# A change to a kernel

A Trainium2 kernel in raw Bass. Each change is traced through the code before it is run; then its result is given, and at the end why.

## The inputs

From the reference program:

~~~python
D_MODEL = 1024
BATCH = 1
SEQ = 512
DEPTH = 1
DEC_BATCH = 1
DEC_SEQ = 64
PAST_LEN = 512
CHUNK = 64
WINDOW = 128
WIN_CHUNKS = WINDOW // CHUNK
ATTN_HEADS = 8
ATTN_KV_HEADS = 2
ATTN_GROUP = ATTN_HEADS // ATTN_KV_HEADS
ATTN_HEAD_DIM = 64
RET_HEADS = 4
RET_KEY_DIM = 128
RET_VALUE_DIM = 256
RET_ROPE_BASE = 10000.0
FFN_HIDDEN = ((8 * D_MODEL + 3 * 256 - 1) // (3 * 256)) * 256
PLE_DIM = 256
NORM_EPS = 1e-6
GN_EPS = 1e-5
IN_SIZES = (ATTN_HEADS * ATTN_HEAD_DIM, ATTN_KV_HEADS * ATTN_HEAD_DIM, ATTN_KV_HEADS * ATTN_HEAD_DIM,
            RET_HEADS * RET_KEY_DIM, RET_HEADS * RET_KEY_DIM, RET_HEADS * RET_VALUE_DIM,
            RET_HEADS * RET_VALUE_DIM, D_MODEL, D_MODEL)
D_IN = sum(IN_SIZES)
kernel_name = 'swa_sink_retention_hybrid_stream_step'
_drawn_inputs = setup_inputs
def setup_inputs(seed: int = 0) -> dict:
    key = jax.random.key(seed)
    ks = jax.random.split(key, 24)
    f32 = jnp.float32
    n_win = min(WINDOW, PAST_LEN)
    def nrm(k, shape, scale):
        return jax.random.normal(k, shape, f32) * scale
    def gain(k):
        return 1.0 + nrm(k, (DEPTH, D_MODEL), 0.01)
    return {
        'x_prompt': nrm(ks[0], (BATCH, SEQ, D_MODEL), 1.0),
        'x_sample': nrm(ks[1], (DEC_BATCH, DEC_SEQ, D_MODEL), 1.0),
        'p_prompt': nrm(ks[2], (DEPTH, BATCH, SEQ, PLE_DIM), 1.0),
        'p_sample': nrm(ks[3], (DEPTH, DEC_BATCH, DEC_SEQ, PLE_DIM), 1.0),
        'cache_attn_k': nrm(ks[4], (DEPTH, DEC_BATCH, n_win, ATTN_KV_HEADS, ATTN_HEAD_DIM), 1.0),
        'cache_attn_v': nrm(ks[5], (DEPTH, DEC_BATCH, n_win, ATTN_KV_HEADS, ATTN_HEAD_DIM), 1.0),
        'state_ret': nrm(ks[6], (DEPTH, DEC_BATCH, RET_HEADS, RET_KEY_DIM, RET_VALUE_DIM), 0.5),
        'g_mix_pre': gain(ks[7]),
        'w_in': nrm(ks[8], (DEPTH, D_MODEL, D_IN), D_MODEL ** -0.5),
        'attn_sinks': nrm(ks[9], (DEPTH, ATTN_HEADS), 1.0),
        'w_branch_attn': nrm(ks[10], (DEPTH, ATTN_HEADS * ATTN_HEAD_DIM, D_MODEL), (ATTN_HEADS * ATTN_HEAD_DIM) ** -0.5),
        'w_branch_ret': nrm(ks[11], (DEPTH, RET_HEADS * RET_VALUE_DIM, D_MODEL), (RET_HEADS * RET_VALUE_DIM) ** -0.5),
        'w_out': nrm(ks[12], (DEPTH, D_MODEL, D_MODEL), D_MODEL ** -0.5),
        'g_mix_post': gain(ks[13]),
        'g_ffn_pre': gain(ks[14]),
        'w_ffn_gate': nrm(ks[15], (DEPTH, D_MODEL, FFN_HIDDEN), D_MODEL ** -0.5),
        'w_ffn_up': nrm(ks[16], (DEPTH, D_MODEL, FFN_HIDDEN), D_MODEL ** -0.5),
        'w_ffn_down': nrm(ks[17], (DEPTH, FFN_HIDDEN, D_MODEL), FFN_HIDDEN ** -0.5),
        'g_ffn_post': gain(ks[18]),
        'w_ple_proj': nrm(ks[19], (DEPTH, PLE_DIM, D_MODEL), PLE_DIM ** -0.5),
        'w_ple_gate': nrm(ks[20], (DEPTH, D_MODEL, D_MODEL), D_MODEL ** -0.5),
    }
def setup_inputs(seed=0):
    import zlib
    import numpy as np
    out = dict(_drawn_inputs(seed))
    spreads = {}
    factors = {'g_mix_pre': 3.462,
     'attn_sinks': 8.0,
     'g_mix_post': 6.909,
     'g_ffn_pre': 7.156,
     'g_ffn_post': 8.0}
    for name, (base, spread) in spreads.items():
        noise = np.random.default_rng([zlib.crc32(name.encode()), seed]).standard_normal(out[name].shape)
        drawn = base * np.exp(spread * noise) if base else spread * noise
        out[name] = __import__('jax').numpy.asarray(drawn.astype(out[name].dtype))
    for name, factor in factors.items():
        out[name] = (out[name] * factor).astype(out[name].dtype)
    return out
~~~

## The kernel

This version passes the check below. Parts that the changes do not touch are left out, as marked.

~~~python
from contextlib import ExitStack
import numpy as np
import concourse.bass as bass
from concourse import mybir
F32 = mybir.dt.float32
F32R = mybir.dt.float32r
ALU = mybir.AluOpType
ACT = mybir.ActivationFunctionType
P = 128
D = 1024
SEQ, DEC = 512, 64
ROWS = SEQ + DEC
HALF = ROWS // 2
PADROWS = ROWS + 64
RT = PADROWS // P
KD = D // P
HEADS, KV, HD = 8, 2, 64
GROUP = HEADS // KV
KW = 2 * P
RH, RK, RV = 4, 128, 256
EV = RV // P
# ... lines 22 to 44 left out
T_ID = 0
# ... lines 46 to 85 left out
def span(start, size):
    return slice(start, start + size) if isinstance(start, int) else bass.ds(start, size)
def wait(eng, sem, value):
    if not (isinstance(value, int) and value <= 0):
        eng.wait_ge(sem, value)
PLACES = [
    [("att", "A", 0), ("ret", "A", 0)],
    [("att", "N", 0)],
    [("ret", "B", 0), ("ret", "A", 1), ("ret", "N", 0)],
    [("att", "B", 0), ("ret", "C", 0)],
    [("att", "C", 0), ("ret", "B", 1), ("ret", "A", 2), ("ret", "N", 1)],
    [("ret", "C", 1), ("att", "A", 1)],
    [("ret", "B", 2), ("ret", "A", 3), ("ret", "N", 2)],
    [("ret", "C", 2), ("att", "N", 1)],
    [("att", "B", 1), ("ret", "B", 3), ("ret", "A", 4), ("ret", "N", 3)],
    [("ret", "C", 3), ("att", "C", 1)],
    [("ret", "B", 4), ("ret", "N", 4), ("v", None, 0)],
    [("ret", "C", 4), ("v", None, 1)],
]
# ... lines 105 to 110 stand in the diff
    if isinstance(b, int) and b == RH:
        return DEC, 0, P + DEC, {0: P, 1: DEC}
    return P, 0, KW, {0: P, 1: P}
GROUPS = (range(0, 8), range(8, 15), range(15, 22))
PLAIN = 3
QUART = KD // 2 * P
HT, HP = 3, HALF // 3
# ... lines 118 to 122 left out
def group_of(i):
    return next(g for g, tiles in enumerate(GROUPS) if i in tiles)
def down_tiles(n):
    return len(GROUPS[n // KD])
def event_order():
    def both(kind, cs):
# ... lines 129 to 134 left out
    for g, tiles in enumerate(GROUPS):
# ... lines 136 to 142 left out
    for g, tiles in enumerate(GROUPS):
# ... lines 144 to 150 left out
def weight_places():
# ... lines 152 to 154 left out
    for n, u in enumerate(use_order()):
# ... lines 156 to 161 left out
        size = 1 if u[0] == "prod" else 2
# ... lines 163 to 184 left out
RAW, LOADS, RAW_FREED = raw_places()
def bank_turns():
    bank, turn = {}, {}
# ... lines 188 to 201 left out
        bank[e], turn[e] = b, used[b]
# ... lines 203 to 212 left out
S_STEP = {PS1: 0, PS2: 1, PS4: 2, PS3: 3}
def encoder_layer(nc, x_p, x_s, p_p, p_s, cache_k, cache_v, state_in, g_mix_pre, w_in, sinks_in,
                  w_ba, w_br, w_out, g_mix_post, g_ffn_pre, w_fg, w_fu, w_fd, g_ffn_post, w_pp, w_pg,
                  table_in, scratch, y_p, y_s, k_p, v_p, r_p, k_s, v_s, r_s):
    with ExitStack() as ctx:
        base = (nc.sbuf_base + 63) // 64 * 64
        cursor = [base]
        def place(name, shape, dt=F32, at=None):
            size = int(np.prod(shape[1:])) * 4
# ... lines 222 to 230 left out
        ident = tab[:, T_ID:T_ID + P]
# ... lines 232 to 241 left out
        zt = place("zt", [P, 2, ROWS])
# ... lines 243 to 259 left out
        o_ret = place("o_ret", [P, KD, ROWS], at=c_at)
# ... lines 261 to 279 left out
        prob = place("prob", [P, GROUP, KW])
        prob_t = place("prob_t", [P, 2, GROUP * P])
# ... lines 282 to 287 left out
        vr = place("vr", [P, 2, RT, RV])
        gr = place("gr", [P, 2, EV, ROWS])
# ... lines 290 to 293 left out
        o_norm = place("o_norm", [P, 2, RV])
# ... lines 295 to 329 left out
        yt = place("yt", [P, 2, HALF])
        y_row = place("y_row", [P, 4, HT, P])
# ... lines 332 to 348 left out
        kept = place("kept", [P, 4, HALF], at=kept_at)
        up = place("up", [P, ROWS], at=sq_at)
        mb = place("mb", [P, ROWS], at=e_at + slab)
        assert e_at + slab + ROWS * 4 <= split_at
# ... lines 353 to 360 stand in the diff
        x_in = [sem(f"x_in{q}") for q in range(QUARTERS)]
        p_in = sem("p_in")
        cache_in = sem("cache_in")
        loaded = [sem(f"loaded{s}") for s in range(4)]
# ... lines 365 to 380 left out
        v_t, v_rows = sem("v_t"), sem("v_rows")
        sg_ready, g_ready = sem("sg_ready"), sem("g_ready")
        att_staged, cache_staged, att_score, att_top, att_exp, att_den, att_prob, att_t = (
            sem("att_staged"), sem("cache_staged"), sem("att_score"), sem("att_top"), sem("att_exp"), sem("att_den"),
            sem("att_prob"), sem("att_t"))
        att_t0, att_t1, att_pv, att_out = sem("att_t0"), sem("att_t1"), sem("att_pv"), sem("att_out")
        ret_kst, ret_qd, ret_A, ret_sd, ret_kd = (
            sem("ret_kst"), sem("ret_qd"), sem("ret_A"), sem("ret_sd"), sem("ret_kd"))
        ret_B, ret_state, ret_mom, ret_grstd, ret_norm, ret_C, ret_gated = (
            sem("ret_B"), sem("ret_state"), sem("ret_mom"), sem("ret_grstd"), sem("ret_norm"),
            sem("ret_C"), sem("ret_gated"))
        state_in_s, state_p_out, state_s_out = sem("state_in_s"), sem("state_p_out"), sem("state_s_out")
# ... lines 393 to 405 left out
        y_ready, y_t, y_rows = sem("y_ready"), sem("y_t"), sem("y_rows")
# ... lines 407 to 410 left out
        CREDIT = 1
# ... lines 412 to 423 left out
        side = [small[:, 1024 + 512 * h:1536 + 512 * h] for h in range(2)]
# ... lines 425 to 434 left out
        def gate_raw(c):
            if c < 4:
                return raw_of(RAW[("gate", c)])
            s = QUARTER[("gate", c)] // 2
            return (wlo_raw if s < 2 else wlo2_raw)[:, s % 2, :]
        def gate_high(c):
            return gate_hi[c // 2][:, c % 2, :] if c < 4 else hi_of(QUARTER[("gate", c)])
        def gate_low(c):
            if c < 4:
                s = RAW[("gate", c)]
                return (raw_lo if s < 2 else raw2_lo)[:, s % 2, :]
            return lo_of(QUARTER[("gate", c)])
        def t_full(t):
# ... lines 448 to 453 stand in the diff
            def load(vs, parts):
                v, s = vs
                wait(sp, lo_ready, 2 * v + s - 1)
                assert len(parts) == 2
                for dst, src in parts:
                    sp.dma_start(dst, src).then_inc(loaded[s], 16)
            def columns(vs, view, col, k0=0, ks=KD):
                first = (ks + 1) // 2
                s = vs[1]
                slot = raw[:, s, :].rearrange("p (k n) -> p k n", n=P)
                load(vs, [(slot[:, 0:first, :], view[:, k0:k0 + first, span(col, P)]),
                          (slot[:, first:ks, :], view[:, k0 + first:k0 + ks, span(col, P)])])
            def q_columns(vs, j):
                slot = raw[:, vs[1], :].rearrange("p (k n) -> p k n", n=P)
                load(vs, [(slot[:, :, 0:HD], wi[:, :, span(C_QA + HD * j, HD)]),
                          (slot[:, :, HD:P], wi[:, :, span(C_QA + HD * (j + GROUP), HD)])])
# ... lines 470 to 472 left out
            def x_quarter(q):
# ... lines 474 to 476 left out
                sp.dma_start(x_row[0:DEC, RT - 1, cols], x_s[0][:, cols]).then_inc(x_in[q], 16)
# ... lines 478 to 501 left out
            def load_two(u, view, col, k0=0, ks=KD):
# ... lines 503 to 508 left out
                first = (ks + 1) // 2
# ... lines 510 to 548 left out
        def _(pe):
            def products(s, a, ks, rhs_h, rhs_l, first, last, tile_at):
                ins = None
                for n, k in enumerate(ks):
                    at = tile_at(k)
                    for m, (w, x) in enumerate(((whi, rhs_h), (whi, rhs_l), (wlo, rhs_h))):
                        for hf in range(2):
                            ins = nc.tensor.matmul(
# ... lines 557 to 559 left out
            def run_unit(vs, wa, rhs, ks=KD, k0=0, first=True, last=True, ready=None,
# ... lines 561 to 566 left out
                if between is not None:
                    for part in (range(ks // 2), range(ks // 2, ks)):
                        ins = products(s, a, part, lambda k: rh_[:, k, :], lambda k: rl_[:, k, :],
# ... lines 570 to 572 left out
                elif ready is None:
                    ins = products(s, a, range(ks), lambda k: rh_[:, k0 + k, :], lambda k: rl_[:, k0 + k, :],
                                   first, last, lambda k: k * P)
                else:
                    for k in range(ks):
                        ready(k0 + k)
                        ins = products(s, a, [k], lambda k: rh_[:, k0 + k, :], lambda k: rl_[:, k0 + k, :],
                                       first and k == 0, last and k == ks - 1, lambda k: k * P)
                ins.then_inc(unit_done, 1)
            def run_pair(units, jobs, rhs, ready, lag, before=None, tail=None):
                for step in range(KD + lag):
                    for n, k in ((0, step), (1, step - lag)):
# ... lines 585 to 594 left out
                        ins = products(s, a, [k], lambda k: rhs[0][:, k, :], lambda k: rhs[1][:, k, :],
# ... lines 596 to 600 left out
            def row_factor(n):
                pe.wait_ge(rstd_ready, n + 1)
                for r in range(RT):
                    size = P if r < RT - 1 else DEC
                    ins = nc.tensor.matmul(small[:, r * P:r * P + size], rstd[0:size, r:r + 1].to_broadcast([size, P]),
# ... lines 606 to 612 left out
            def x_transposes(k):
# ... lines 614 to 619 left out
                src, col = (x_row, k * P) if k < KD else (p_row, (k - KD) * P)
                for r in range(RT):
                    size = P if r < RT - 1 else DEC
                    ins = nc.tensor.transpose(small[:, at + r * P:at + r * P + size],
                                              src[0:size, r, col:col + P], ident[0:size, 0:size])
                ins.then_inc(xt_psum, 1)
# ... lines 626 to 643 left out
            vt_tmp = prob[:, 0:3, :].rearrange("p j n -> p (j n)")
            for r in range(RT):
                size = P if r < RT - 1 else DEC
                nc.tensor.transpose(att[0:size, r * P:(r + 1) * P], vt_tmp[:, r * P:r * P + size], ident)
            nc.tensor.transpose(small[:, 1024:1152], kt[:, P + SEQ - P:P + SEQ], ident)
            nc.tensor.transpose(small[0:DEC, 1152:1280], kt[:, P + SEQ:P + ROWS], ident)
            nc.tensor.transpose(small[:, 1664:1664 + 4 * KD], g_row[:, :], ident[0:4 * KD, 0:4 * KD])
            nc.tensor.matmul(small[:, 1728:1728 + HEADS], ones[0:1, :], sink_row[0:1, :], start=True, stop=True)
            nc.tensor.transpose(small[:, 1536:1664], ck_row[:, :], ident).then_inc(kv_t, 1)
            for n in (2, 3):
                run_unit(unit(U_Q + n), unit(J_Q + n), (xh, xl))
            def att_piece(piece, p, b):
                n = 2 * b + p
                nq, k0, k1, tiles = block_size(b)
                if piece == "A":
                    if isinstance(b, int) and b == 0 and p == 0:
                        pe.wait_ge(va_rows, 2)
                    pe.wait_ge(att_staged, b + 1)
                    if isinstance(b, int) and b == RH:
                        pe.wait_ge(cache_staged, 1)
                    wait(pe, att_out, n)
                    wait(pe, v_rows, 2 * b)
                    for j in range(2):
                        for g in range(KV):
                            slot = 2 * g + j
                            ins = nc.tensor.matmul(att[0:nq, slot * KW + k0:slot * KW + k1],
                                                   q_st[64 * g:64 * g + 64, 2 * p + j, 0:nq],
                                                   k_st[64 * g:64 * g + 64, k0:k1], start=True, stop=True)
                    ins.then_inc(att_score, 1)
# ... lines 673 to 682 stand in the diff
                    pe.wait_ge(att_t1, n + 1)
                    for t, nk in tiles.items():
                        for g in range(KV):
                            ins = nc.tensor.matmul(att[64 * g:64 * g + 64, 0:2 * nq], v_st[0:nk, t, 64 * g:64 * g + 64],
                                                   prob_t[0:nk, t, 2 * g * nq:2 * (g + 1) * nq],
                                                   start=t == min(tiles), stop=t == 1)
                    ins.then_inc(att_pv, 1)
            def ret_piece(piece, c, r, slot):
                n = 5 * r + c
                if piece == "A":
                    pe.wait_ge(ret_sd, n + CREDIT)
                    pe.wait_ge(ret_kd, n + CREDIT)
                    pe.wait_ge(ret_gated, 5 * r + max(0, c - 1) + CREDIT)
                    pe.wait_ge(rotated, 2 * r + 2)
                    pe.wait_ge(ret_kst, n + 1 + CREDIT)
                    nc.tensor.matmul(ret_s, rk_st[:, c % 2, :], qr[:, slot, c * P:(c + 1) * P] if isinstance(slot, int)
                                     else qr[:, bass.ds(slot, 1), c * P:(c + 1) * P].rearrange("p a n -> p (a n)"),
                                     start=True, stop=True)
                    nc.tensor.transpose(ret_kt, rk_st[:, c % 2, :], ident).then_inc(ret_A, 1)
                elif piece == "B":
                    pe.wait_ge(ret_sd, n + 1 + CREDIT)
                    pe.wait_ge(ret_kd, n + 1 + CREDIT)
                    pe.wait_ge(ret_qd, n + 1 + CREDIT)
                    pe.wait_ge(ret_state, n + CREDIT)
                    pe.wait_ge(ret_norm, n + CREDIT)
                    pe.wait_ge(v_rows, 2 * r + 2)
                    v = vr[:, slot, c, :] if isinstance(slot, int) else \
                        vr[:, bass.ds(slot, 1), c, :].rearrange("p a n -> p (a n)")
                    if c == RT - 1:
                        pe.wait_ge(state_in_s, 16 * (r + 1))
                    nc.tensor.matmul(ret_o, s_dec[:, c % 2, :], v, start=True, stop=c == 0)
                    if c > 0:
                        nc.tensor.matmul(ret_o, q_dec[:, c % 2, :], (state_s if c == RT - 1 else state_p)[:, :],
                                         start=False, stop=True)
                    nc.tensor.matmul(ret_dl, k_dec[:, c % 2, :], v, start=True, stop=True).then_inc(ret_B, 1)
                elif piece == "C":
                    pe.wait_ge(ret_norm, n + 1 + CREDIT)
# ... lines 720 to 727 stand in the diff
                pe.wait_ge(acc_free[a], w + 1)
# ... lines 729 to 737 stand in the diff
                        att_piece(piece, c, b)
                    elif kind == "ret" and r is not None:
                        ret_piece(piece, c, r, slot)
                    elif kind == "v" and h is not None:
# ... lines 742 to 758 left out
            merge(U_MRG, J_MRG, 4, 0, ready=(lambda k: pe.wait_ge(branch_lo, k + 1),
                                             lambda k: pe.wait_ge(branch_lo, GROUP + k + 1)))
# ... lines 761 to 796 left out
            def half_unit(kind, c, h, x_h, x_l, ks=KD, ready=None, hooks={}):
# ... lines 798 to 800 left out
                for k in range(ks):
                    if ready is not None:
                        ready(k)
                    ins = triple(e, weight((kind, c), k), x_h[:, k, cols(h)], x_l[:, k, cols(h)], k == 0, k == ks - 1)
# ... lines 805 to 808 left out
            def several(kind, jobs, x_h, x_l, ks=KD, ready=None, hooks={}):
                for k in range(ks):
                    if ready is not None:
                        ready(k)
                    for c, h in jobs:
# ... lines 814 to 817 left out
                        ins = triple(e, weight((kind, c), k), x_h[:, k, cols(h)], x_l[:, k, cols(h)], k == 0, k == ks - 1)
# ... lines 819 to 822 left out
            def half_sums_of(h, ready):
                pe.wait_ge(*ready)
                for i in range(HT):
                    at = h * HALF + i * HP
                    ins = nc.tensor.matmul(side[h][0:HP, HALF + i:HALF + i + 1], sqacc[:, at:at + HP], ones[:, 0:1],
                                           start=True, stop=True)
                ins.then_inc(half_sums[h], 1)
            def half_factor(h, n):
                pe.wait_ge(half_rstd[h], n + 1)
                for i in range(HT):
                    ins = nc.tensor.matmul(side[h][:, i * HP:(i + 1) * HP],
# ... lines 834 to 854 left out
            def ple_units(cs):
                for c in cs:
                    for h in range(2):
                        e = ("ple", c, h)
                        open_bank(e)
                        for k in range(KP):
                            at = slice(c * P, (c + 1) * P)
                            ins = triple(e, (whi_p[:, k, at], wlo_p[:, k, at]), ph[:, k, cols(h)], pl[:, k, cols(h)],
# ... lines 863 to 879 left out
            def product(i, t):
# ... lines 881 to 886 left out
                for k in range(KD // 2):
                    ins = triple(e, weight(e, k), x_h[:, k, :], x_l[:, k, :], k == 0, k == KD // 2 - 1)
# ... lines 889 to 891 left out
            for g, tiles in enumerate(GROUPS):
                for i in tiles:
# ... lines 894 to 896 left out
                c0, ks = KD * g, len(tiles)
                several("down", ((c0, 0), (c0, 1)), fh, fl, ks, ready=lambda k: f_wait(tiles[k]))
# ... lines 899 to 902 left out
                half_unit("down", c, 0, fh, fl, ks)
            half_unit("down", c0 + 4, 1, fh, fl, ks, hooks={4: lambda: half_sums_of(0, (sq_added, 24))})
            half_unit("down", c0 + 5, 1, fh, fl, ks, hooks={1: lambda: half_factor(0, 2)})
            half_unit("down", c0 + 6, 1, fh, fl, ks)
            half_unit("down", c0 + 7, 1, fh, fl, ks)
            def y_transposes(n):
# ... lines 909 to 916 stand in the diff
            several("gate", ((2, 0), (3, 0)), yh, yl, hooks={0: lambda: half_factor(1, 2)})
            several("gate", ((0, 1), (1, 1)), yh, yl, ready=lambda k: pe.wait_ge(y_lo, 3 * KD + k + 1),
                    hooks={5: lambda: y_transposes(0)})
            several("gate", ((2, 1), (3, 1)), yh, yl, hooks={1: lambda: y_transposes(1), 3: lambda: y_transposes(2),
                                                             5: lambda: y_transposes(3)})
            half_unit("gate", 4, 0, yh, yl, hooks={1: lambda: y_transposes(4), 4: lambda: y_transposes(5)})
            half_unit("gate", 4, 1, yh, yl, hooks={1: lambda: y_transposes(6), 3: lambda: y_transposes(7),
                                                   5: lambda: y_transposes(8)})
            for c in range(5, KD):
                for h in range(2):
                    half_unit("gate", c, h, yh, yl, hooks={4: lambda: y_transposes(2 * c + h - 1)})
# ... lines 928 to 930 left out
        def _(act):
            def split_hi(vs, n=KD * P):
                v, s = vs
                act.wait_ge(loaded[s], 32 * (v + 1))
                wait(act, unit_done, 2 * v + s - 1)
                nc.scalar.activation(whi[:, s, 0:n], raw[:, s, 0:n], ACT.Copy).then_inc(hi_ready, 1)
            def settled():
                act.sem_inc(act_passed, 1)
            act.dma_start(ident, table_in[:, T_ID:T_ID + P]).then_inc(ident_in, 16)
            act.dma_start(g_row[0:KD, :], g_mix_pre[0].rearrange("(k p) -> k p", p=P)).then_inc(gain_in, 16)
            for s_ in (state_p_out, state_s_out):
                act.sem_inc(s_, 16 * CREDIT)
            def row_squares(r):
                size = P if r < RT - 1 else DEC
                for q in range(QUARTERS):
                    act.wait_ge(x_in[q], 32)
                wait(act, squares_ready, r)
                nc.scalar.activation(square[0:size, :], x_row[0:size, r, :], ACT.Square,
                                     accum_out=rowsum[0:size, r:r + 1]).then_inc(squares_ready, 1)
# ... lines 950 to 961 left out
            def row_factor(n):
                act.wait_ge(bcast_done, n + 1)
                nc.scalar.activation(rb[:, :], small[:, 0:ROWS], ACT.Copy).then_inc(rb_ready, 1)
# ... lines 965 to 967 left out
            for k in range(KP):
                act.wait_ge(xt_copied, KD + k + 1)
                nc.scalar.activation(ph[:, k, :], (ta, tb)[k][:, :], ACT.Copy).then_inc(ph_ready, 1)
# ... lines 971 to 973 left out
            nc.scalar.activation(va[0:DEC, RT, :], att[0:DEC, SEQ:SEQ + P], ACT.Copy).then_inc(va_rows, 1)
            nc.scalar.activation(k_row[:, 0, :], small[:, 1024:1152], ACT.Copy)
            nc.scalar.activation(k_row[0:DEC, 1, :], small[0:DEC, 1152:1280], ACT.Copy).then_inc(kv_rows, 1)
            split_hi(unit(U_HEAD))
            split_hi(unit(U_HEAD + 1))
            def att_piece(piece, p, b):
                n = 2 * b + p
                nq, k0, k1, tiles = block_size(b)
                if piece == "A":
                    act.wait_ge(att_top, n + 1)
                    for j in range(GROUP):
                        nc.scalar.activation(prob[0:nq, j, k0:k1], prob[0:nq, j, k0:k1], ACT.Exp,
# ... lines 986 to 996 stand in the diff
                    settled()
                    nc.scalar.activation(o_att[:, 2 * p:2 * p + 2, span(P * b, nq)], src, ACT.Copy).then_inc(att_out, 1)
            def head_job(t, h):
                w, a = unit(J_HEAD + t, 6, h)
                if t in (0, 2):
                    act.wait_ge(acc_free[a], w + 1)
                    m = 2 * h + t // 2
                    wait(act, rotated, m)
                    wait(act, g_ready, m)
                    nc.scalar.activation(tb[0:64, :], zt[64:128, a, :], ACT.Copy)
                    nc.scalar.activation(tb[64:128, :], zt[0:64, a, :], ACT.Copy).then_inc(swap_ready, 1)
                elif t in (1, 5):
                    act.wait_ge(acc_free[a], w + 1)
                    m = 2 * h + t // 5
                    wait(act, g_ready, m)
                    act.wait_ge(rotated, m + 1)
                    nc.scalar.activation(tb[:, :], zt[:, a, :], ACT.Sigmoid).then_inc(sg_ready, 1)
            def state_piece(piece, c, r):
                if piece == "A" and c == 1:
                    act.wait_ge(state_s_out, 16 * (r + CREDIT))
# ... lines 1017 to 1019 left out
                elif piece == "B" and c >= RT - 2:
                    out, st, done = ((r_p, state_p, state_p_out), (r_s, state_s, state_s_out))[c - (RT - 2)]
                    act.wait_ge(ret_state, 5 * r + c + 1 + CREDIT)
                    settled()
                    act.dma_start(out[0, 0, span(r, 1)].rearrange("a d e -> d (a e)"), st[:, :]).then_inc(done, 16)
# ... lines 1025 to 1039 left out
            def gate(w, a, dst):
# ... lines 1041 to 1048 left out
            def branch_parts(tiles):
                for k in tiles:
                    dst, src = (ah[:, k, :], o_att[:, k, :]) if k < GROUP else \
# ... lines 1052 to 1241 left out
            def product_out(i, t, first, last):
# ... lines 1243 to 1251 left out
                if t == PS3:
                    for p in (PA1, PS4):
                        gate = ("prod", i, p)
# ... lines 1255 to 1275 left out
            def down_square(c, h):
                e = ("down", 2 * KD + c, h)
                act.wait_ge(bank_read[BANK[e]], TURN[e] + 1)
                if c == 0:
                    dst = sqacc[:, cols(h)]
                else:
                    n = SQUARES.index((c, h))
                    act.wait_ge(sq_added, len(SQUARES) + max(n - 1, 0))
                    dst = sq_out[:, n % 2, :]
                nc.scalar.activation(dst, wd[:, c, cols(h)], ACT.Square).then_inc(sq_ready, 1)
# ... lines 1286 to 1308 left out
            def gate_out(n):
                e = Y_ORDER[n]
                act.wait_ge(pe_done, EVENT[e])
                wait(act, y_ready, n - 1)
                nc.scalar.activation(tb[:, cols(n % 2)], bank_of(e), ACT.Sigmoid).then_inc(bank_read[BANK[e]], 1)
                if e[2] == 1 and e[1] < 4:
                    gate_operand(e[1] + 4)
# ... lines 1316 to 1322 stand in the diff
            for n in range(4):
                y_rows_out(n)
                gate_out(n + 4)
            y_rows_out(4)
            y_rows_out(5)
# ... lines 1328 to 1336 left out
        def _(dve):
            def settled():
                dve.sem_inc(dve_passed, 1)
# ... lines 1340 to 1344 left out
            def row_factor(n, src, done):
                dve.wait_ge(done[0], done[1])
                nc.vector.tensor_scalar(rowvar[:, 0:RT], src, 1.0 / D, EPS, ALU.mult, ALU.add).then_inc(var_ready, 1)
# ... lines 1348 to 1352 left out
            nc.vector.tensor_copy(gains[:, 0:KD], small[:, 1536:1536 + KD]).then_inc(gain_ready, 1)
# ... lines 1354 to 1417 left out
            def att_piece(piece, p, b):
                n = 2 * b + p
                nq, k0, k1, tiles = block_size(b)
                if piece == "A":
# ... lines 1422 to 1425 left out
                    for j in range(GROUP):
                        nc.vector.tensor_tensor_reduce(
                            out=prob[0:nq, j, k0:k1], in0=att[0:nq, j * KW + k0:j * KW + k1], in1=mcol, scale=SCALE,
                            scalar=sinks[0:nq, sink_of(p, j):sink_of(p, j) + 1], op0=ALU.add, op1=ALU.max,
                            accum_out=top[0:nq, j:j + 1]).then_inc(dve_top, 1)
                    dve.wait_ge(dve_top, 6 * n + 4)
                    nc.vector.tensor_scalar(neg_top[0:nq, :], top[0:nq, :], -1.0, None, ALU.mult).then_inc(dve_top, 1)
                    dve.wait_ge(dve_top, 6 * n + 5)
                    pair = sinks[0:nq, :].rearrange("p (g j) -> p g j", g=KV)[:, :, 2 * p:2 * p + 2]
                    nc.vector.tensor_tensor(top[0:nq, :].rearrange("p (g j) -> p g j", g=KV), pair,
                                            neg_top[0:nq, :].rearrange("p (g j) -> p g j", g=KV), ALU.add).then_inc(att_top, 1)
                elif piece == "N":
                    dve.wait_ge(att_exp, n + 1)
                    nc.vector.tensor_tensor(den[0:nq, :], den[0:nq, :], sink_exp[0:nq, :], ALU.add).then_inc(dve_top, 1)
                    dve.wait_ge(dve_top, 6 * n + 6)
                    nc.vector.reciprocal(den[0:nq, :], den[0:nq, :]).then_inc(att_den, 1)
                    dve.wait_ge(att_den, n + 1)
                    for j in range(GROUP):
                        ins = nc.vector.tensor_scalar(prob[0:nq, j, k0:k1], prob[0:nq, j, k0:k1], den[0:nq, j:j + 1], None,
                                                      ALU.mult)
# ... lines 1446 to 1452 stand in the diff
                n = 5 * r + c
                at, size = row_tile(c)
                if piece == "A":
                    dve.wait_ge(ret_B, n + 1 + CREDIT - earlier_use(c))
                    q = qr[:, span(slot, 1), c * P:(c + 1) * P].rearrange("p a n -> p (a n)")
                    nc.vector.tensor_tensor(q_dec[:, c % 2, :], q, tab[:, span(T_QD + P * r, P)], ALU.mult).then_inc(ret_qd, 1)
                    dve.wait_ge(ret_A, n + 1 + CREDIT)
                    nc.vector.tensor_tensor(s_dec[:, c % 2, :], ret_s, tab[:, span(T_DEC + P * r, P)], ALU.mult).then_inc(ret_sd, 1)
                    nc.vector.tensor_scalar(k_dec[:, c % 2, :], ret_kt, tab[:, span((T_KDS if c == RT - 1 else T_KD) + r, 1)],
                                            None, ALU.mult).then_inc(ret_kd, 1)
                elif piece == "B":
                    dve.wait_ge(ret_B, n + 1 + CREDIT)
                    if c == 0:
                        dve.wait_ge(state_p_out, 16 * (r + CREDIT))
                        nc.vector.tensor_scalar(state_p[:, :], ret_dl, 1.0, None, ALU.mult).then_inc(ret_state, 1)
                    else:
                        st, gl = (state_s, T_GLS) if c == RT - 1 else (state_p, T_GL)
                        nc.vector.scalar_tensor_tensor(st[:, :], st[:, :], tab[:, span(gl + r, 1)], ret_dl,
                                                       ALU.mult, ALU.add).then_inc(ret_state, 1)
                    nc.vector.bn_stats(stats[:, 0:6], ret_o).then_inc(dve_ret, 1)
# ... lines 1473 to 1477 left out
                elif piece == "N":
                    dve.wait_ge(ret_grstd, n + 1 + CREDIT)
                    dve.wait_ge(ret_C, n + 1 + CREDIT - earlier_use(c))
                    nc.vector.tensor_scalar(o_norm[:, c % 2, :], ret_o, moments[:, 0:1], grstd[:, 0:1],
                                            ALU.subtract, ALU.mult).then_inc(ret_norm, 1)
# ... lines 1483 to 1491 stand in the diff
                if t in (1, 3):
                    wait(dve, g_ready, 2 * h + t // 3)
                scaled_out(zt[:, a, :], w, a, U_HEAD + t + 6 * h)
            def rotate(t, h, slot):
                m = 2 * h + t // 2
                dve.wait_ge(swap_ready, m + 1)
                nc.vector.tensor_tensor(tb[:, :], tb[:, :], rot[:, 1, :], ALU.mult).then_inc(dve_rot, 1)
                dve.wait_ge(dve_rot, m + 1)
                dve.wait_ge(cos_ready, m + 1)
                if not isinstance(h, int):
                    dve.wait_ge(ret_A, 5 * (h - 1) + CREDIT)
                    dve.wait_ge(ret_kst, 5 * (h - 1) + CREDIT)
                dst = (qr if t == 0 else kr)[:, span(slot, 1), 0:ROWS].rearrange("p a n -> p (a n)")
                nc.vector.tensor_tensor(dst, ta[:, :], tb[:, :], ALU.add).then_inc(rotated, 1)
            def v_out(e, h, slot):
# ... lines 1507 to 1516 stand in the diff
                    if kind == "att":
                        att_piece(piece, c, b)
                    elif kind == "ret" and r is not None:
                        ret_piece(piece, c, r, rslot)
# ... lines 1521 to 1533 left out
            def branch_parts(tiles):
                for k in tiles:
                    dst, hi, src = (al[:, k, :], ah[:, k, :], o_att[:, k, :]) if k < GROUP else \
                        (rl[:, k - GROUP, :], rh[:, k - GROUP, :], o_ret[:, k - GROUP, :])
                    dve.wait_ge(branch_hi, k + 1)
                    nc.vector.tensor_tensor(dst, src, hi.bitcast(F32), ALU.subtract).then_inc(branch_lo, 1)
            for t in range(8):
# ... lines 1541 to 1545 left out
                wait(dve, gate_sig[a], t // 2)
# ... lines 1547 to 1552 left out
            def gated(u, j, per, c, n, slot, col):
# ... lines 1554 to 1556 left out
                gate = sig[:, span(slot, 1), n, :].rearrange("p a (h n) -> p (a h) n", h=2)
# ... lines 1558 to 1562 left out
            def merged_lo(c):
                dve.wait_ge(m_hi, c + 1)
                dst = ml[:, span(c, 1), :].rearrange("p a n -> p (a n)")
# ... lines 1566 to 1599 left out
            def lo(u):
                dve.wait_ge(hi_ready, MADE[u])
                q = QUARTER[u]
                dst, high = lo_of(q), hi_of(q).bitcast(F32)
                if u[0] != "prod":
                    n = (down_tiles(u[1]) if u[0] == "down" else KD) * P
                    src = raw_of(RAW[u])
                else:
                    n = QUART
                    if u[2] in (PA0, PA1):
                        src = raw_of(RAW[("prod", u[1], 0)])[:, (0 if u[2] == PA0 else QUART):]
                    elif u[2] == PB1:
                        src = raw_of(RAW[("prod", u[1], 1)])[:, QUART:]
                    else:
                        src = s_sum[:, S_STEP[u[2]], :]
# ... lines 1615 to 2071 left out
~~~

## The check

Each version is built for the chip and then run in the instruction-level simulator with its race detector on. The run must end, and the outputs must be finite and agree with the reference within bounds. A version can fail by a data race, a semaphore race, a deadlock, NaN or inf, wrong values, a read of memory that it has not written, or a refusal by the build. The simulator fills memory that was never written with NaN and refuses most reads of bytes that still belong to an earlier tile.

## Change 1, to the kernel above

~~~diff
--- before.py
+++ after.py
@@ -105,6 +105,7 @@
 BRANCH_TILES = (0, 5, 10, GROUP + KD)
 def earlier_use(c):
     return 1 if c == 0 else 2
+TILE = P // 2
 def block_size(b):
     if isinstance(b, int) and b == 0:
         return P, P, KW, {1: P}
@@ -353,8 +354,9 @@
         acc = ctx.enter_context(nc.psum_tensor("acc", [P, 2, 2, 512], F32))
         small = ctx.enter_context(nc.psum_tensor("small", [P, 2048], F32))
         att = small[:, 0:1024]
-        ret_s, ret_kt, ret_ot = small[:, 1024:1152], small[:, 1152:1280], small[:, 1280:1536]
-        ret_o, ret_dl = small[:, 1536:1792], small[:, 1792:2048]
+        ret_o, ret_s = small[:, 1024:1280], small[:, 1280:1408]
+        ret_dl, ret_kt = small[:, 1536:1792], small[:, 1792:1920]
+        ret_ot = [small[:, 1408 + 512 * u:1536 + 512 * u] for u in range(2)]
         tables_in = sem("tables_in")
         gains_in = sem("gains_in")
         ident_in, gain_in = sem("ident_in"), sem("gain_in")
@@ -448,6 +450,12 @@
             return (t_low_part if t < 2 else t_high_part)[:, t % 2]
         def halves(ap):
             return ap.rearrange("p (h n) -> p h n", h=2)
+        def prob_half(u, tiles):
+            t0 = min(tiles)
+            return prob_t[:, t0:, :].rearrange("p t (j n) -> p (t j) n", n=P)[:, :, TILE * u:TILE * (u + 1)]
+        def att_half(u, tiles):
+            at = GROUP * min(tiles) * TILE
+            return att[:, 512 * u + at:512 * (u + 1)].rearrange("p (j n) -> p j n", n=TILE)
         block = ctx.enter_context(nc.Block())
         @block.sync
         def _(sp):
@@ -673,10 +681,17 @@
                 elif piece == "B":
                     pe.wait_ge(att_prob, n + 1)
                     pe.wait_ge(att_top, n + 1)
+                    pe.wait_ge(ident_in, 16)
                     for t, nk in tiles.items():
                         for j in range(GROUP):
-                            ins = nc.tensor.transpose(att[0:nk, t * 512 + j * nq:t * 512 + (j + 1) * nq],
-                                                      prob[0:nq, j, t * P:t * P + nk], ident[0:nq, 0:nq])
+                            if nq < P:
+                                ins = nc.tensor.transpose(att[0:nk, t * 512 + j * nq:t * 512 + (j + 1) * nq],
+                                                          prob[0:nq, j, t * P:t * P + nk], ident[0:nq, 0:nq])
+                                continue
+                            for u in range(2):
+                                at, rows = 512 * u + (GROUP * t + j) * TILE, slice(TILE * u, TILE * (u + 1))
+                                ins = nc.tensor.transpose(att[:, at:at + TILE], prob[rows, j, t * P:(t + 1) * P],
+                                                          ident[rows, rows])
                     ins.then_inc(att_t, 1)
                 elif piece == "C":
                     pe.wait_ge(att_t0, n + 1)
@@ -720,8 +735,12 @@
                     pe.wait_ge(ret_gated, n + CREDIT)
                     pe.wait_ge(ret_sd, 5 * r + min(c + 2, RT) + CREDIT)
                     pe.wait_ge(ret_kd, 5 * r + min(c + 2, RT) + CREDIT)
+                    pe.wait_ge(ident_in, 16)
                     for e in range(EV):
-                        ins = nc.tensor.transpose(ret_ot[:, e * P:(e + 1) * P], o_norm[:, c % 2, e * P:(e + 1) * P], ident)
+                        for u in range(1 if c == RT - 1 else 2):
+                            rows = slice(TILE * u, TILE * (u + 1))
+                            ins = nc.tensor.transpose(ret_ot[u][:, e * TILE:(e + 1) * TILE],
+                                                      o_norm[rows, c % 2, e * P:(e + 1) * P], ident[rows, rows])
                     ins.then_inc(ret_C, 1)
             def v_transposes(e, h):
                 w, a = unit(J_HEAD + (3, 4)[e], 6, h)
@@ -729,9 +748,14 @@
                 wait(pe, v_rows, 2 * h + e)
                 pe.wait_ge(att_t1, 2 * h + 2)
                 pe.wait_ge(att_out, 2 * h + 2)
-                for r in range(RT - 1):
-                    nc.tensor.transpose(att[:, r * P:(r + 1) * P], zt[:, a, r * P:(r + 1) * P], ident)
-                nc.tensor.transpose(att[0:DEC, SEQ:SEQ + P], zt[:, a, SEQ:ROWS], ident).then_inc(v_t, 1)
+                pe.wait_ge(ident_in, 16)
+                for r in range(RT):
+                    size = P if r < RT - 1 else DEC
+                    for u in range(2):
+                        at, cells = 512 * u + r * TILE, slice(TILE * u, TILE * (u + 1))
+                        ins = nc.tensor.transpose(att[0:size, at:at + TILE], zt[cells, a, r * P:r * P + size],
+                                                  ident[cells, cells])
+                ins.then_inc(v_t, 1)
             def pieces(place, h, b, r, slot):
                 for kind, piece, c in PLACES[place]:
                     if kind == "att":
@@ -909,8 +933,10 @@
                 pe.wait_ge(y_ready, n + 1)
                 wait(pe, y_rows, n - 1)
                 for i in range(HT):
-                    ins = nc.tensor.transpose(side[n % 2][0:HP, i * P:(i + 1) * P],
-                                              yt[:, n % 2, i * HP:(i + 1) * HP], ident)
+                    for u in range(2):
+                        at, cells = 256 * (n % 2) + i * TILE, slice(TILE * u, TILE * (u + 1))
+                        ins = nc.tensor.transpose(side[u][0:HP, at:at + TILE], yt[cells, n % 2, i * HP:(i + 1) * HP],
+                                                  ident[cells, cells])
                 ins.then_inc(y_t, 1)
             several("gate", ((0, 0), (1, 0)), yh, yl, ready=lambda k: pe.wait_ge(y_lo, 2 * KD + k + 1),
                     hooks={5: lambda: half_sums_of(1, (sq_added, 28))})
@@ -986,11 +1012,12 @@
                                              bias=neg_top[0:nq, j:j + 1], accum_out=den[0:nq, j:j + 1])
                     nc.scalar.activation(sink_exp[0:nq, :], top[0:nq, :], ACT.Exp).then_inc(att_exp, 1)
                 elif piece == "B":
-                    if 0 in tiles:
-                        act.wait_ge(att_t, n + 1)
-                        nc.scalar.activation(prob_t[:, 0, 0:GROUP * nq], att[:, 0:GROUP * nq], ACT.Copy).then_inc(att_t0, 1)
+                    act.wait_ge(att_t, n + 1)
+                    if nq < P:
+                        dst, src = prob_t[:, 0, 0:GROUP * nq], att[:, 0:GROUP * nq]
                     else:
-                        act.sem_inc(att_t0, 1)
+                        dst, src = prob_half(0, tiles), att_half(0, tiles)
+                    nc.scalar.activation(dst, src, ACT.Copy).then_inc(att_t0, 1)
                 elif piece == "C":
                     act.wait_ge(att_pv, n + 1)
                     src = att[:, 0:2 * nq].rearrange("p (j n) -> p j n", j=2)
@@ -1316,7 +1343,8 @@
             def y_rows_out(n):
                 act.wait_ge(y_t, n + 1)
                 wait(act, y_out[n % 4], Y_BEFORE[n])
-                nc.scalar.activation(y_row[0:HP, n % 4, :, :].rearrange("p i n -> p (i n)"), side[n % 2][0:HP, 0:HT * P],
+                both = small[0:HP, 1024:2048].rearrange("p (u q i n) -> p q i u n", u=2, q=2, n=TILE)
+                nc.scalar.activation(y_row[0:HP, n % 4, :, :].rearrange("p i (u n) -> p i u n", u=2), both[:, n % 2, 0:HT],
                                      ACT.Copy).then_inc(y_rows, 1)
             for n in range(4):
                 gate_out(n)
@@ -1446,7 +1474,11 @@
                     ins.then_inc(att_prob, 1)
                 elif piece == "B":
                     dve.wait_ge(att_t, n + 1)
-                    nc.vector.tensor_copy(prob_t[0:tiles[1], 1, 0:GROUP * nq], att[0:tiles[1], 512:512 + GROUP * nq]).then_inc(att_t1, 1)
+                    if nq < P:
+                        dst, src = prob_t[0:tiles[1], 1, 0:GROUP * nq], att[0:tiles[1], 512:512 + GROUP * nq]
+                    else:
+                        dst, src = prob_half(1, tiles), att_half(1, tiles)
+                    nc.vector.tensor_copy(dst, src).then_inc(att_t1, 1)
             def row_tile(c):
                 return (c * P, P if c < RT - 1 else DEC)
             def ret_piece(piece, c, r, slot):
@@ -1483,9 +1515,9 @@
                 elif piece == "C":
                     dve.wait_ge(ret_C, n + 1 + CREDIT)
                     dve.wait_ge(g_ready, 2 * r + 2)
-                    dst = o_ret[:, span(EV * r, EV), at:at + size]
-                    src = ret_ot.rearrange("p (e n) -> p e n", e=EV)[:, :, 0:size]
-                    gate = gr[:, span(slot, 1), :, at:at + size].rearrange("p a e n -> p (a e) n")
+                    dst = o_ret[:, span(EV * r, EV), at:at + size].rearrange("p e (u n) -> p e u n", n=TILE)
+                    src = small[:, 1024:2048].rearrange("p (u e n) -> p e u n", u=2, n=TILE)[:, 6:6 + EV, 0:size // TILE, :]
+                    gate = gr[:, span(slot, 1), :, at:at + size].rearrange("p a e (u n) -> p (a e) u n", n=TILE)
                     nc.vector.tensor_tensor(dst, src, gate, ALU.mult).then_inc(ret_gated, 1)
             def job_out(t, h):
                 w, a = unit(J_HEAD + t, 6, h)
@@ -1507,10 +1539,10 @@
                 dve.wait_ge(v_t, 2 * h + e + 1)
                 if not isinstance(h, int):
                     dve.wait_ge(ret_B, 5 * (h - 1) + CREDIT)
-                dst = vr[:, span(slot, 1), :, e * P:(e + 1) * P].rearrange("p a r n -> p (a r) n")
-                nc.vector.tensor_scalar(dst[:, 0:RT - 1, :], att[:, 0:512].rearrange("p (r n) -> p r n", n=P), 1.0, None,
-                                        ALU.mult)
-                nc.vector.tensor_scalar(dst[0:DEC, RT - 1, :], att[0:DEC, SEQ:SEQ + P], 1.0, None,
+                dst = vr[:, span(slot, 1), :, e * P:(e + 1) * P].rearrange("p a r (u n) -> p (a r) u n", u=2)
+                src = att.rearrange("p (u r n) -> p r u n", u=2, n=TILE)
+                nc.vector.tensor_scalar(dst[:, 0:RT - 1, :, :], src[:, 0:RT - 1, :, :], 1.0, None, ALU.mult)
+                nc.vector.tensor_scalar(dst[0:DEC, RT - 1, :, :], src[0:DEC, RT - 1, :, :], 1.0, None,
                                         ALU.mult).then_inc(v_rows, 1)
             def pieces(place, h, b, r, slot, rslot):
                 for kind, piece, c in PLACES[place]:
~~~

### Trace

1. The hunks, in order.
 - `TILE = P // 2` = 64.
 - PSUM map of `small` (2048 fp32, four banks of 512). `ret_o` moves to 1024:1280, `ret_s` to 1280:1408, `ret_dl` to 1536:1792, `ret_kt` to 1792:1920. `ret_ot` becomes two pieces, 1408:1536 and 1920:2048.
 - Helpers `prob_half` and `att_half`.
 - PE attention B: transposes split by 64-row halves, half u into bank u.
 - PE retention C: the same split into `ret_ot[u]`.
 - `v_transposes`: the same split, `att` at 512u + 64r.
 - `y_transposes`: half u into `side[u]`, column 256(n%2) + 64i.
 - ACT attention B: reads half 0, and now always waits on `att_t`.
 - ACT `y_rows_out`: reads both `side` banks.
 - DVE attention B: reads half 1.
 - DVE retention C: source picked from both banks.
 - DVE `v_out`: source picked from both banks.

2. Row-tile legality. A transpose from partitions 0:64 and one from 64:128 use different row tiles. The Trainium skill (PSUM page) says different row tiles must not write one bank at the same time. In attention B, u=0 writes columns 0..511 and u=1 writes 512..1023, so they use different banks. In retention C, 1408:1536 is bank 2 and 1920:2048 is bank 3. V and y also put u in its own bank. The operand and the identity slice `ident[rows, rows]` start on the same partition. The pairing is clean.

3. Attention B indices. At b=0, tiles is {1}: PE writes at 512u + (4+j)·64, which is 256..511 of bank u. `att_half` gives at = 4·1·64 = 256, so it reads 512u+256 to 512(u+1). For a middle block, t in {0,1}, eight runs of 64 fill the bank and are read in (t j) order. `prob_half` puts run (t,j) at column j·128 + 64u of `prob_t[:, t]`, which is what the PV matmul consumes with nq=128. At b=RH, nq=64 and the old layout is kept on all three engines. ACT reads bank 0 and DVE reads bank 1 on full blocks, as on the short one. PE C waits `att_t0` and `att_t1` before rewriting bank 0. `sem_inc(att_t0, 1)` is gone, but the copy increments it once for b=0. This closes.

4. V indices. For r=0..4, `at` runs 0..256 (+64) inside bank u. The DVE view (u r n) with n=64 gives column 512u + 64r. The last r uses `0:DEC` rows on both sides. PE waits `att_t1` and `att_out` first, and the next attention A waits `v_rows`. This closes.

5. Retention C values. With 64-column runs from 1024, run 6 starts at 1408 and run 7 at 1472; the second bank's start at 1920 and 1984. These match `ret_ot[u]` columns e·64. For c=4 the size is 64, so only u=0 is written and `size // TILE` = 1 is read. The values agree.

6. Retention banks. Before, bank 2 held `ret_s`, `ret_kt`, `ret_ot`, and bank 3 held `ret_o`, `ret_dl`. The waits follow that division: A waits for `ret_gated`, which guards bank 2; B waits for `ret_state` and `ret_norm`, which guard bank 3. Now bank 2 holds `ret_o`, `ret_s` and half of `ret_ot`, and bank 3 holds `ret_dl`, `ret_kt` and the other half. Does piece A of c+1 still stay off the readers of piece B of c?
 Place 2 is `("ret", "B", 0), ("ret", "A", 1), ("ret", "N", 0)`. Take r=0.
 - PE B0 ends with `.then_inc(ret_B, 1)`.
 - DVE B0 waits `ret_B` ≥ 2, then reads `ret_dl` (bank 3), then `bn_stats(stats[:, 0:6], ret_o)` (bank 2).
 - PE A1 (n=1) waits `ret_sd` ≥ 2 and `ret_kd` ≥ 2, both met by A0 plus the credit and already needed by B0. It also waits `ret_gated` ≥ 1 (credit alone), `rotated` ≥ 2, and `ret_kst` ≥ 3.
 None of the first four names a DVE read of B0. The increment of `ret_kst` is in left-out lines; its name and its buffer `rk_st` concern staging of k, but the printed lines do not settle what it follows. If it does not follow B0's reads, A1 writes `ret_s` in bank 2 and `ret_kt` in bank 3 while DVE reads `ret_o` and `ret_dl` there.

7. A second pair avoids that unseen producer. Can PE B1 run over DVE C0's read of `ret_ot`? B1 waits `ret_sd` ≥ 3, `ret_kd` ≥ 3, `ret_qd` ≥ 3, `ret_state` ≥ 2, `ret_norm` ≥ 2, `v_rows` ≥ 2. The DVE increments behind these come from A1, B0, N0 and, for `v_rows`, `v_out`, all issued before C0 in place 3. C0 signals only `ret_gated`, and B1 has no wait on it. The attention C piece between waits `att_t0` and `att_t1`, and DVE's `att_t1` copy stands before ret C0 in place 3. So B1's `ret_o` matmul into bank 2 and `ret_dl` matmul into bank 3 are not held by these waits behind `tensor_tensor(dst, src, gate)` reading 1408.. and 1920... In the old map that read was in bank 2 and B1 wrote only bank 3.

8. The y transposes. `wait(pe, y_rows, n - 1)` lets y_transposes(n) start when the reads of n−2 are done. Formerly n and n−1 used `side[n % 2]`, separate banks. Now y_transposes(1) writes columns 256..447 of both banks, with `wait(pe, y_rows, 0)` void and `y_ready` ≥ 2 the only printed guard besides. ACT `y_rows_out(0)` waits `y_t` ≥ 1 and reads columns 0..191 of both banks. The bytes are disjoint and the banks are the same. The same holds in the middle: n=5 requires 4 rows copied, while copy 4 is the fifth. At the last, n=15 requires 14, and that wait alone leaves copy 14 out. The parity columns protect bytes, not banks.

9. What that costs. The Trainium skill's PSUM page says that TensorE writing while ScalarE or VectorE reads the same bank and quadrant is a collision even at disjoint columns, raises an error, and must be guarded by bank. The transposes write `0:HP` = 96 partitions and ACT reads 96, so quadrants 0 to 2 coincide. The retention matmuls and reads cover all 128.

10. Weighing. Indices, shapes and counts agree, and no wait has lost its increment. The faults are missing bank guards after data moved between banks: first met is retention A1 or B1 against DVE's reads of B0 or C0; later, y_transposes(n) against `y_rows_out(n-1)`, visible wholly in the printed waits. The forecast is a PSUM bank conflict reported as a data race, most likely in the first retention head.

Verdict before the run: it fails with a data race (chance of passing: 6 in 100).

### Result

The version failed with a data race.

~~~text
PsumBankConflict: PSUM bank conflict (core 0): DVE READ(small) and the earlier PE WRITE(small) both use PSUM bank 7, partitions 0-31, and nothing orders them: the earlier instruction is PE instruction #772 and engine DVE is only synchronized with PE instructions through #770.
Prior Instruction I-1673 :  PE Matmult out=[dt.float32@small_set+1792:[[2048, 128], [1, 128]]] in=[dt.float32@tab_49_set:[[1936, 128], [1, 128]], dt.float32@rk_st_100_set+128:[[256, 128], [1, 128]]] start_tensor_calc=True stop_tensor_calc=True is_transpose=True tile_size=(128, 128) tile_position=(0, 0)  update:S[ret_A]++1
Current Instruction I-9597 : DVE TensorScalarPtr wait:S[state_p_out]>=R[DVE_tmp_9594] out=[dt.float32@state_p_105_set:[[256, 128], [1, 256]]] in=[dt.float32@small_set+1536:[[2048, 128], [1, 256]], 1] op0=AluOpType.mult reverse0=False op1=AluOpType.bypass reverse1=False apply_transpose=False is_tensor_scalar_addr=False is_scalar_tensor_tensor=False is_tensor_tensor_scan=False negate_second_output=False  update:S[ret_state]++1
~~~

## Trying a fix

Step 6 found this: PE #772 is A1's `ret_kt` transpose at 1792, unordered against B0's DVE read of `ret_dl` at 1536, both in bank 7. A must follow both DVE reads of B; steps 7 and 8 name the missing guards before B and `y_transposes`.

~~~diff
--- before.py
+++ after.py
@@ -709,4 +709,5 @@
                     pe.wait_ge(ret_kd, n + CREDIT)
                     pe.wait_ge(ret_gated, 5 * r + max(0, c - 1) + CREDIT)
+                    pe.wait_ge(ret_state, n + CREDIT)
                     pe.wait_ge(rotated, 2 * r + 2)
                     pe.wait_ge(ret_kst, n + 1 + CREDIT)
@@ -719,4 +720,5 @@
                     pe.wait_ge(ret_kd, n + 1 + CREDIT)
                     pe.wait_ge(ret_qd, n + 1 + CREDIT)
+                    pe.wait_ge(ret_gated, n + CREDIT)
                     pe.wait_ge(ret_state, n + CREDIT)
                     pe.wait_ge(ret_norm, n + CREDIT)
@@ -932,5 +934,5 @@
             def y_transposes(n):
                 pe.wait_ge(y_ready, n + 1)
-                wait(pe, y_rows, n - 1)
+                wait(pe, y_rows, n)
                 for i in range(HT):
                     for u in range(2):
@@ -1495,4 +1497,5 @@
                 elif piece == "B":
                     dve.wait_ge(ret_B, n + 1 + CREDIT)
+                    nc.vector.bn_stats(stats[:, 0:6], ret_o).then_inc(dve_ret, 1)
                     if c == 0:
                         dve.wait_ge(state_p_out, 16 * (r + CREDIT))
@@ -1502,5 +1505,4 @@
                         nc.vector.scalar_tensor_tensor(st[:, :], st[:, :], tab[:, span(gl + r, 1)], ret_dl,
                                                        ALU.mult, ALU.add).then_inc(ret_state, 1)
-                    nc.vector.bn_stats(stats[:, 0:6], ret_o).then_inc(dve_ret, 1)
                     dve.wait_ge(dve_ret, 2 * n + 1)
                     settled()
~~~

With `bn_stats` first, `ret_state` follows both reads of B, so A may write both banks; `ret_gated` holds B behind C. DVE B0 was synchronized only through PE #770, so it needs nothing later from PE and the new wait in A closes no cycle. The risk is `y_transposes(8)`: it now needs `y_rows_out(7)`, whose place against `gate_out(9)` is in left-out lines. If it comes after, the run deadlocks. Chance of passing: 70 in 100.

The patched version passed the check.

The run confirms that the three waits and the moved `bn_stats` together clear the check without a deadlock; no hunk was tested alone, and it was not run on a chip. The patch cures the fault and keeps the whole change. It gives up overlap: A with B's reads, B with C's read, `y_transposes(n)` with copy n−1. The forecast left the place of `y_rows_out(7)` open; the pass bears out that it precedes `gate_out(9)`.

## Why change 1 failed

The rule is that accesses by two engines to the same PSUM bank and 32-partition quadrant must be ordered, even at disjoint columns. It comes from the message and from the Trainium skill's PSUM page. Before the change `ret_kt` stood at 1152:1280, one bank below `ret_dl`, so A's waits were enough.

A chip would be harmed if the accesses overlap in time: the page reports `PSUM_COLLISION` and wrong data for a VectorE read against a TensorE write. Not run there.

The trace in hindsight. The forecast was right, and step 6 decided it. It left the producer of `ret_kst` open because those lines are left out; the message settles that doubt, since nothing orders the two.

Step 10 says the y fault is "visible wholly in the printed waits". The `y_ready` wait also stands before the write, and its producer is left out, so the printed waits alone do not settle whether it orders the write after that copy. Step 8's n=15 rests on left-out lines too, since the printed hooks end at 2·7+1−1 = 14.

The faults of steps 7 and 8 were never reported by a run, so no run shows that their guards were needed. The patched version adds a guard for each: B waits `ret_gated` at `n + CREDIT`, and the y wait became `wait(pe, y_rows, n)`. "First retention head" holds, as the message gives PE #772, which by count through the kernel is A1 at r=0.

To carry over. When a change moves PSUM regions between banks, list for each bank every access by each engine, and check that any two accesses from different engines that share a quadrant are ordered one way or the other, even at disjoint columns.
